# A change to a kernel

A Trainium2 kernel in raw Bass. Each change is traced through the code before it is run; then its result is given, and at the end why.

## The inputs

From the reference program:

~~~python
D_MODEL = 2048
BATCH = 1
SEQ = 256
DEPTH = 2
GRID_W = 64
CTX_LEN = 256
N_MIXERS = 2
N_ATTN = (DEPTH + N_MIXERS - 1) // N_MIXERS
N_CONV = DEPTH // N_MIXERS
DIFF_HEADS = 8
HEAD_DIM = 128
V_HEAD_DIM = 2 * HEAD_DIM
QK_WIDTH = DIFF_HEADS * 2 * HEAD_DIM
V_WIDTH = DIFF_HEADS * V_HEAD_DIM
QKV_WIDTH = 2 * QK_WIDTH + V_WIDTH
ROPE_THETA = 10000.0
Q_BLOCK = 128
CONV_W = 3
D_FF = 5632
N_MOD = 6
EPS = 1e-6
kernel_name = "hybrid_diffattn_shortconv_dit_trunk"
_drawn_inputs = setup_inputs
def setup_inputs(seed: int = 0) -> dict:
    key = jax.random.key(seed)
    ks = jax.random.split(key, 24)
    f32 = jnp.float32
    nrm = lambda k, shape, s: jax.random.normal(k, shape, f32) * s
    d = D_MODEL
    return {
        "x": nrm(ks[0], (BATCH, SEQ, d), 1.0),
        "c": nrm(ks[1], (BATCH, d), 1.0),
        "ctx": nrm(ks[2], (BATCH, CTX_LEN, d), 1.0),
        "c_ctx": nrm(ks[3], (d,), 1.0),
        "w_ada": nrm(ks[4], (DEPTH, d, N_MOD * d), 0.5 * d ** -0.5),
        "b_ada": nrm(ks[5], (DEPTH, N_MOD * d), 0.02),
        "attn_w_qkv": nrm(ks[6], (N_ATTN, d, QKV_WIDTH), d ** -0.5),
        "attn_w_o": nrm(ks[7], (N_ATTN, V_WIDTH, d), V_WIDTH ** -0.5),
        "attn_lambda_q1": nrm(ks[8], (N_ATTN, HEAD_DIM), 0.1),
        "attn_lambda_k1": nrm(ks[9], (N_ATTN, HEAD_DIM), 0.1),
        "attn_lambda_q2": nrm(ks[10], (N_ATTN, HEAD_DIM), 0.1),
        "attn_lambda_k2": nrm(ks[11], (N_ATTN, HEAD_DIM), 0.1),
        "attn_subln_gain": 1.0 + nrm(ks[12], (N_ATTN, V_HEAD_DIM), 0.02),
        "sconv_w_in": nrm(ks[13], (N_CONV, d, 3 * d), d ** -0.5),
        "sconv_conv": nrm(ks[14], (N_CONV, CONV_W, d), CONV_W ** -0.5),
        "sconv_w_out": nrm(ks[15], (N_CONV, d, d), d ** -0.5),
        "ffn_w_up": nrm(ks[16], (DEPTH, d, 2 * D_FF), d ** -0.5),
        "ffn_conv": nrm(ks[17], (DEPTH, CONV_W, 2 * D_FF), CONV_W ** -0.5),
        "ffn_w_down": nrm(ks[18], (DEPTH, D_FF, d), D_FF ** -0.5),
        "final_gain": 1.0 + nrm(ks[19], (d,), 0.02),
    }
def setup_inputs(seed=0):
    import zlib
    import numpy as np
    out = dict(_drawn_inputs(seed))
    spreads = {}
    factors = {'attn_lambda_q1': 5.025,
     'attn_lambda_k1': 6.644,
     'attn_lambda_q2': 5.146,
     'attn_lambda_k2': 4.212,
     'attn_subln_gain': 8.0,
     'final_gain': 2.919}
    for name, (base, spread) in spreads.items():
        noise = np.random.default_rng([zlib.crc32(name.encode()), seed]).standard_normal(out[name].shape)
        drawn = base * np.exp(spread * noise) if base else spread * noise
        out[name] = __import__('jax').numpy.asarray(drawn.astype(out[name].dtype))
    for name, factor in factors.items():
        out[name] = (out[name] * factor).astype(out[name].dtype)
    return out
~~~

## The kernel

This version passes the check below. Parts that the changes do not touch are left out, as marked.

~~~python
import concourse.bass as bass
from concourse import mybir
from contextlib import ExitStack
import math
F32 = mybir.dt.float32
F32R = mybir.dt.float32r
ACT = mybir.ActivationFunctionType
ALU = mybir.AluOpType
AX_X = mybir.AxisListType.X
P = 128
D = 2048
T = 256
KT = D // P
HEADS = 8
QK = 2048
D_FF = 5632
FT = D_FF // P
GRID_W = 64
# ... lines 19 to 26 left out
ADA_COLS = 512
ADA_SLABS = 6 * D // ADA_COLS
ADA_FIRST = 2 * D // ADA_COLS
# ... lines 30 to 33 left out
UNITS, SLABS = {}, {}
_u, _s = V_UNITS, 0
for _name, (_slabs, _units) in PHASES.items():
    UNITS[_name], SLABS[_name] = _u, _s
    _u += _slabs * _units
    _s += _slabs
B0, B1, COND, FGAIN, SUBLN, LAMB = 0, 96, 192, 224, 240, 242
CONV = (246, 246 + 3 * 88 + 3 * 16)
SCONV = 246 + 3 * 88
VECS = 246 + 3 * 88 + 3 * 16 + 3 * 88
# ... lines 44 to 52 stand in the diff
def sums_at(u):
    return ((0,), (1,), (2, 3), (4,), (5,), (6,), (7,), ())[u]
def down_tiles(k):
    return (4 * k, 4) if k < 8 else (32 + 3 * (k - 8), 3)
def program(nc, x, c, ctx_in, c_ctx, w_ada, b_ada, w_qkv, w_o, lq1, lk1, lq2, lk2, subln, w_in, conv_in,
# ... lines 58 to 61 left out
    ada_w = [tiles(w_ada[l]) for l in range(2)]
# ... lines 63 to 65 left out
    with ExitStack() as scope:
        KB = 1024
        start = (nc.sbuf_base + 511) // 512 * 512
        at_x = start
        at_u = at_x + 32 * KB
# ... lines 71 to 77 left out
        def at(name, shape, dt, offset):
            return nc.alloc_sbuf_tensor_at(name, shape, dt, offset=offset)
# ... lines 80 to 99 left out
        ctx_tok = at("ctx_tok", [P, 2, D], F32, at_u + 16 * KB)
        xn_l = at("xn_l", [P, KT, T], F32, at_res)
        xn_c = at("xn_c", [P, KT, T], F32, at_u + 32 * KB)
        early_ring = at("early_ring", [P, 2, 2, ADA_COLS], F32, at_u + 80 * KB)
        early_sum = at("early_sum", [P, ADA_COLS], F32, at_x + 16 * KB)
        start_ring = at("start_ring", [P, 4, 2, ADA_COLS], F32, at_u + 48 * KB)
# ... lines 106 to 111 stand in the diff
        v_rows = at("v_rows", [P, 4, D], F32, at_u)
        k_t = at("k_t", [P, 2 * HEADS, 2 * T], F32, at_u + 32 * KB)
        cs = at("cs", [P, KT, 2 * T], F32R, at_u + 64 * KB)
        attn = at_u + 64 * KB
# ... lines 116 to 135 left out
        ones = little("ones", [P, P])
# ... lines 137 to 142 left out
        vec = little("vec", [P, VECS])
        cond = little("cond", [P, 2, KT])
# ... lines 145 to 162 left out
        ps = scope.enter_context(nc.psum_tensor("ps", [P, 8, 512], F32))
        sem = lambda name: scope.enter_context(nc.semaphore(name))
        vecs_loaded, ident_loaded, x_loaded, ctx_loaded = sem("vecs_loaded"), sem("ident_loaded"), sem("x_loaded"), sem("ctx_loaded")
        vec0_loaded, vec0_turned, vec0_made = sem("vec0_loaded"), sem("vec0_turned"), sem("vec0_made")
        first_full = [sem(f"first_full{n}") for n in range(16)]
        first_used = sem("first_used")
        early_full = [sem("early_full0"), sem("early_full1")]
        v_kept, v_added = sem("v_kept"), sem("v_added")
        rope_loaded = sem("rope_loaded")
        start_full = [sem(f"start_full{n}") for n in range(4)]
        start_used = sem("start_used")
        sums_full = [sem(f"sums_full{n}") for n in range(4)]
        start_step, start_reduced = sem("start_step"), sem("start_reduced")
        ones_made, vecs_turned, vecs_made, plus_one = sem("ones_made"), sem("vecs_turned"), sem("vecs_made"), sem("plus_one")
        cond_made, lam_multiplied, lam_summed, lam_exped, lam_part, lam_made = (
            sem("cond_made"), sem("lam_multiplied"), sem("lam_summed"), sem("lam_exped"), sem("lam_part"), sem("lam_made"))
        rows_squared, rows_var, rows_inv, rows_rstd, rows_normed = (
            sem("rows_squared"), sem("rows_var"), sem("rows_inv"), sem("rows_rstd"), sem("rows_normed"))
        xn_turned, xn_kept, ctx_kept = sem("xn_turned"), sem("xn_kept"), sem("ctx_kept")
        mod_copied, mod_turned, mod_made, h_made, h_hi = (
            sem("mod_copied"), sem("mod_turned"), sem("mod_made"), sem("h_made"), sem("h_hi"))
        raw_full = [sem(f"raw_full{n}") for n in range(RING)]
# ... lines 185 to 190 stand in the diff
        rot_made, rope_part, rope_done = sem("rot_made"), sem("rope_part"), sem("rope_done")
        taps_mid, taps_first, taps_done = sem("taps_mid"), sem("taps_first"), sem("taps_done")
        silu_made, gated, act_hi_made, act_made = sem("silu_made"), sem("gated"), sem("act_hi_made"), sem("act_made")
        gx_made, z_mul, z_hi_made, z_made = sem("gx_made"), sem("z_mul"), sem("z_hi_made"), sem("z_made")
        res_made, sq_made, sq_added = sem("res_made"), sem("sq_made"), sem("sq_added")
        var_made, inv_made, rstd_made, xm_made, xh_made, xh_hi = (
            sem("var_made"), sem("inv_made"), sem("rstd_made"), sem("xm_made"), sem("xh_made"), sem("xh_hi"))
        scores_made, max_made, neg_made, exp_done = sem("scores_made"), sem("max_made"), sem("neg_made"), sem("exp_done")
        sum_inv, lam_scaled, p1_scaled, a_made = sem("sum_inv"), sem("lam_scaled"), sem("p1_scaled"), sem("a_made")
        at_made, at_copied, o_made, o_copied, o_squared = (
            sem("at_made"), sem("at_copied"), sem("o_made"), sem("o_copied"), sem("o_squared"))
        o_var, o_inverted, o_root, o_normed, o_turned, o_gained, o_hi = (
            sem("o_var"), sem("o_inverted"), sem("o_root"), sem("o_normed"), sem("o_turned"), sem("o_gained"), sem("o_hi"))
        xt_turned, xt_kept, xt_loaded = sem("xt_turned"), sem("xt_kept"), sem("xt_loaded")
        fin_gained, fin_turned, fin_kept, fin_stored = sem("fin_gained"), sem("fin_turned"), sem("fin_kept"), sem("fin_stored")
        fin_scaled = [sem("fin_scaled0"), sem("fin_scaled1")]
        block = scope.enter_context(nc.Block())
        def wait(eng, s, n):
            if isinstance(n, int) and n <= 0:
                return
            eng.wait_ge(s, n)
        def first(i, h):
            return isinstance(i, int) and i == 0 and h == 0
        def loop(eng, n, body):
            body(0)
            if n > 1:
                with eng.Fori(1, n) as i:
                    body(i)
        def pair_loop(eng, body):
            body(0)
            body(1)
            with eng.Fori(2, 4) as i:
                body(i)
        def o_loop(eng, body):
            body(1)
# ... lines 226 to 237 stand in the diff
                return ada_w[0][:, 2 * q:2 * q + 2, col:col + ADA_COLS]
            def to_multiply(n):
                g, q = n // 8 + 1, n % 8
                wait(sp, start_used, n - 3)
                sp.dma_start(start_ring[:, n % 4, :, :], ada_rows(q, SH1 * P + g * ADA_COLS)).then_inc(start_full[n % 4], 16)
            def to_sum(n):
                g, q = n // 8 + 1, n % 8
                sp.wait_ge(start_step, 32 if n < 4 else 32 + 4 * (n - 3))
                sp.dma_start(sums_slot(n), ada_rows(q, SC1 * P + g * ADA_COLS)).then_inc(sums_full[n % 4], 16)
            def load(quad, slot, w, tile, n_tiles, col):
                wait(sp, lo_made, 4 * quad + slot - 3)
# ... lines 249 to 251 left out
            def v_unit(n):
                g, slab, k = n // 8, n % 8 // 2, n % 2
                wait(sp, lo_made, n - 3)
                sp.dma_start(wide[:, n % 4, :, :], qkv_w[:, 4 * g + 2 * k:4 * g + 2 * k + 2, slab * VSLAB + 2 * QK:(slab + 1) * VSLAB + 2 * QK]
                             ).then_inc(raw_full[n % 4], 16)
            for q in range(8):
                for b, col in enumerate((SC1, SH1)):
                    sp.dma_start(first_chunk(b, q), ada_rows(q, col * P)).then_inc(first_full[8 * b + q], 16)
# ... lines 260 to 310 left out
        def _(pool):
            nc.gpsimd.memset(ones[:, :], 1.0).then_inc(ones_made, 1)
# ... lines 313 to 322 left out
                          (r[0:88, 5 + n, :], rows(conv_ffn[1, n]))]
            for dst, src in loads:
                pool.dma_start(dst, src).then_inc(vecs_loaded, 16)
            assert len(loads) == 21
            def ada_slab(j, layer, col, slots=ADA_SLOTS):
                for q in range(8):
                    if isinstance(j, int) and q == 0:
                        pool.wait_ge(xs_ready, 8)
                        pool.dma_start(rope_cos[:, :], rope_cos_in).then_inc(rope_loaded, 16)
                        pool.dma_start(rope_sin[:, :], rope_sin_in).then_inc(rope_loaded, 16)
                    wait(pool, ada_step, 16 * j + (2 * q + 2 - 2 * slots))
                    pool.dma_start(ada_slot(q % slots),
                                   ada_w[layer][:, 2 * q:2 * q + 2, bass.ds(col, ADA_COLS)]
                                   ).then_inc(ada_full[q % slots], 16)
            pool.wait_ge(first_used, 8)
            for j in range(ADA_WIDE[0]):
                for q in range(8):
                    wait(pool, ada_step, 16 * j + 2 * q - 2)
                    pool.dma_start(early_ring[:, q % 2, :, :],
                                   ada_w[0][:, 2 * q:2 * q + 2, (ADA_FIRST + j) * ADA_COLS:(ADA_FIRST + j + 1) * ADA_COLS]
                                   ).then_inc(early_full[q % 2], 16)
            wide_slab = lambda j: ada_slab(j, 0, j * ADA_COLS + ADA_FIRST * ADA_COLS, ADA_SLOTS_KV)
            wide_slab(ADA_WIDE[0])
            with pool.Fori(ADA_WIDE[0] + 1, ADA_WIDE[1]) as j:
# ... lines 347 to 356 stand in the diff
            rows = lambda v: v.rearrange("(t p) -> t p", p=P)
            se.dma_start(vec_rows[96:112, 0, :], rows(c[0])).then_inc(vec0_loaded, 16)
            se.dma_start(vec_rows[112:128, 0, :], rows(c_ctx)).then_inc(vec0_loaded, 16)
            se.dma_start(vec_rows[0:96, 0, :], rows(b_ada[0])).then_inc(vec0_loaded, 16)
            se.wait_ge(vec0_made, 1)
            nc.scalar.activation(cond[:, :, :], vec[:, COND:COND + 32].rearrange("p (c k) -> p c k", c=2), ACT.Silu).then_inc(cond_made, 1)
            for n, (loaded, tok) in enumerate(((x_loaded, x_tok), (ctx_loaded, ctx_tok))):
                se.wait_ge(loaded, 16)
                for t in range(2):
                    wait(se, rows_squared, 2 * n + t)
# ... lines 367 to 375 left out
            def copy_rows(g):
# ... lines 377 to 380 left out
                wait(se, mod_turned, g)
# ... lines 382 to 391 left out
            def hi(quad, slot, n_tiles=KU):
                se.wait_ge(raw_full[slot], 16 * quad + 16)
                wait(se, w_used, 4 * quad + slot - 3)
# ... lines 395 to 403 left out
            def keep_v(n):
                slab = n // 2
                se.wait_ge(w_used, n + 1)
                bank = task_bank(n)
                nc.scalar.activation(v_rows[:, 2 * (n % 2):2 * (n % 2) + 2, slab * VSLAB:(slab + 1) * VSLAB], ps[:, bank:bank + 2, :], ACT.Copy
                                     ).then_inc(v_kept, 1)
            for g in range(4):
                for u in range(8):
# ... lines 412 to 421 left out
                    if u == 7 and g < 3:
                        if g == 1:
                            se.wait_ge(ada_reduced, ADA_WIDE[0])
                        modulate(g + 1, 0)
                        modulate(g + 1, 1)
            def copy_a(phase, s, bank, dst, per_slab=4):
                if phase == "o" and isinstance(s, int) and s == 0:
                    se.wait_ge(w_used, UNITS["o"] + O_FIRST.index((0, 3)) + 1)
# ... lines 430 to 532 left out
            def square_o(h, parity):
                for t in range(2):
# ... lines 535 to 537 left out
                    nc.scalar.activation(o_square[:, :], o_rows[:, parity, t, :], ACT.Square,
                                         accum_out=o_sum[:, t, bass.ds(h, 1)]).then_inc(o_squared, 1)
            def root(h):
                se.wait_ge(o_inverted, h + 1)
                nc.scalar.activation(o_rstd[:, :, bass.ds(h, 1)], o_inv[:, :, bass.ds(h, 1)], ACT.Sqrt).then_inc(o_root, 1)
            def gain(h):
# ... lines 544 to 549 left out
                nc.scalar.activation(heads_out[:, bass.ds(2 * h, 2), 0:T], o_feat[:, :, :], ACT.Copy).then_inc(o_hi, 1)
# ... lines 551 to 577 left out
            def keep_x(*parts):
                if parts[0] == 0:
                    se.wait_ge(ada_step, 16 * ADA_WIDE[1])
# ... lines 581 to 604 left out
            se.wait_ge(ada_added, 12)
            def o_pair(i):
                for h in range(2):
                    for k in range(4):
                        hi(2 * i + (UNITS["o"] // 4 + h), k)
                        if isinstance(i, int) and h == 0 and k < 2:
                            res_point(k + 2, "o", 0, 0, RES["o"])
# ... lines 612 to 618 stand in the diff
                                hi(4 * i + (UNITS[phase] // 4 + 2 * p + h), k)
                                if first(i, p + h):
                                    tail(k)
                                elif h == 0:
                                    v_up_point(k, phase, 2 * i + (p - 1), 1)
                                else:
                                    g_point(k, phase, 2 * i + p, 0)
                                    if k == 1 and not first(i, p):
                                        up_hi(phase, 2 * i + (p - 1))
                up_loop(se, phase, four)
            def down(phase, up_phase):
# ... lines 630 to 640 left out
                                    keep_rows(2 * i + (h - 1), 1 - h)
                loop(se, 4, pair)
            def o_tail(k):
                res_point(k, "o", 7, 1, RES["o"])
# ... lines 645 to 651 stand in the diff
                    if k == 2:
                        wait(se, gx_made, j)
                        copy_a("sin", 3 * j, 2 * h, part_a[:, :, :])
                elif which == 1:
                    if k == 2:
                        wait(se, taps_done, j + TAPS["sin"])
                        copy_a("sin", 3 * j + 1, 2 * h, y[:, :, :])
                    if k == 3:
                        se.wait_ge(gx_made, j + 1)
                        wait(se, z_mul, j)
# ... lines 662 to 665 left out
                else:
                    if k == 2:
                        wait(se, z_made, j)
                        copy_a("sin", 3 * j + 2, 2 * h, part_c[:, :, :])
                    if k == 3:
                        se.wait_ge(z_mul, j + 1)
                        nc.scalar.activation(z[:, bass.ds(2 * j, 2), 0:T], part_c[:, :, :], ACT.Copy).then_inc(z_hi_made, 1)
            def sin_six(i):
                for n in range(6):
                    for k in range(4):
                        hi(6 * i + (UNITS["sin"] // 4 + n), k)
# ... lines 677 to 683 stand in the diff
                        else:
                            sin_point(k, 2 * i + n // 3, (n - 1) % 2, n % 3 - 1)
            pair_loop(se, sin_six)
            def so_pair(i):
# ... lines 688 to 694 stand in the diff
                        else:
                            res_point(k, "so", 2 * i + (h - 1), 1 - h, RES["so"])
            loop(se, 4, so_pair)
# ... lines 698 to 704 stand in the diff
            for k in range(4):
                res_point(k, "dn1", 7, 1, RES["dn1"], 12)
            nc.scalar.activation(row_rstd[:, 2:3], row_inv[:, 2:3], ACT.Sqrt)
            keep_rows(7, 1)
# ... lines 709 to 714 left out
        def _(ve):
# ... lines 716 to 727 left out
            nc.vector.tensor_copy(ctx_mod[:, :], vec[:, 0:32]).then_inc(plus_one, 1)
            def norm_rows(n, tok):
                of = slice(2 * n, 2 * n + 2)
                ve.wait_ge(rows_squared, 2 * n + 2)
                nc.vector.tensor_scalar(row_var[:, of], row_sum[:, of], 1.0 / D, EPS, ALU.mult, ALU.add).then_inc(rows_var, 1)
# ... lines 733 to 738 left out
            def turn_kept():
# ... lines 740 to 748 left out
                nc.vector.tensor_tensor(lam_prod[:, :], lam4[:, 0, :], lam4[:, 1, :], ALU.mult).then_inc(lam_multiplied, 1)
# ... lines 750 to 768 left out
            def start_chunk(g, q):
# ... lines 770 to 776 left out
                for t in (2 * q, 2 * q + 1):
                    for m in range(2):
                        w, scalar = rows[:, t % 2, :], cond[:, m, t:t + 1]
                        if t == 0:
                            wait(ve, start_reduced, g)
                            nc.vector.tensor_scalar(start_sum[:, m, :], w, scalar, None, ALU.mult).then_inc(start_step, 1)
                        else:
                            ve.wait_ge(start_step, 32 * g + 2 * t + m - 1)
                            nc.vector.scalar_tensor_tensor(out=start_sum[:, m, :], in0=w, scalar=scalar, in1=start_sum[:, m, :],
                                                           op0=ALU.mult, op1=ALU.add).then_inc(start_step, 1)
# ... lines 787 to 811 left out
            def add_v(n):
                slab = n % 8 // 2
                ve.wait_ge(w_used, n + 1)
                bank = task_bank(n)
                v = v_rows[:, 2 * (n % 2):2 * (n % 2) + 2, slab * VSLAB:(slab + 1) * VSLAB]
                wait(ve, v_added, n - 15)
                nc.vector.tensor_tensor(v, v, ps[:, bank:bank + 2, :], ALU.add).then_inc(v_added, 1)
            def ada_chunk(j, q, sums=ada_sum, buffers=1):
                if isinstance(j, int) and j < ADA_WIDE[0]:
                    ve.wait_ge(early_full[q % 2], 64 * j + 16 * (q // 2 + 1))
                    rows = early_ring[:, q % 2, :, :]
                elif buffers == 2:
                    slot = q % ADA_SLOTS_KV
                    ve.wait_ge(ada_full[slot], 32 * j + 16 * (q // ADA_SLOTS_KV + 1 - 2 * ADA_WIDE[0]))
                    rows = ada_slot(slot)
                else:
                    slot = q % ADA_SLOTS
                    ve.wait_ge(ada_full[slot], 64 * j + 16 * (q // ADA_SLOTS + 1 - 2 * ADA_WIDE[0] - 2 * ADA_WIDE[1]))
                    rows = ada_slot(slot)
                for b in range(2):
                    t = 2 * q + b
                    w, scalar = rows[:, b, :], cond[:, 0, t:t + 1]
                    if t == 0:
                        wait(ve, ada_reduced, j + (1 - buffers))
                        nc.vector.tensor_scalar(sums[:, :], w, scalar, None, ALU.mult).then_inc(ada_step, 1)
                    else:
# ... lines 838 to 846 stand in the diff
                    n = 8 * g + u
                    if n + 2 < V_UNITS:
                        lo((n + 2) // 4, (n + 2) % 4)
                    if n >= 10:
# ... lines 851 to 873 left out
            def ada_in_pair(phase, i, h, k):
                j = 2 * i + ADA_AT[phase]
                sums = (ada_sum, ada_sum_b)[h]
                ada_chunk(j + h, 2 * k, sums, 2)
                ada_chunk(j + h, 2 * k + 1, sums, 2)
                if k == 3:
                    ada_add(j + (h - 1))
            def ada_spread(j, n):
# ... lines 882 to 904 stand in the diff
            two = lambda t: t[:, :].unsqueeze(1).broadcast_to([P, 2, T])
            def rope(r, dst, n_slabs):
                if isinstance(r, int) and r == 0:
# ... lines 908 to 911 left out
                nc.vector.tensor_tensor(rot[:, :, :], rot[:, :, :], two(rope_sin), ALU.mult).then_inc(rope_part, 1)
                ve.wait_ge(rope_part, r + 1)
                nc.vector.tensor_tensor(dst, dst, rot[:, :, :], ALU.add).then_inc(rope_done, 1)
            def k_point(k, s, h):
                if k == 2:
                    kc = k_t[:, bass.ds(2 * s, 2), T:2 * T]
                    ve.wait_ge(ctx_copied, s + 1)
                    nc.vector.tensor_tensor(kc, kc, ps[:, 2:4, T:2 * T], ALU.add).then_inc(ctx_read, 1)
# ... lines 920 to 925 left out
            def res_point(k, phase, s, h, gate):
# ... lines 927 to 935 left out
                if k == 3 and not (isinstance(s, int) and s == 7):
                    n = s + RES[phase]
                    ve.wait_ge(sq_made, n + 1)
                    if isinstance(s, int) and s == 0:
                        nc.vector.tensor_copy(part_b[:, :, :], part_c[:, :, :]).then_inc(sq_added, 1)
                    else:
                        ve.wait_ge(sq_added, n)
                        nc.vector.tensor_tensor(part_b[:, :, :], part_b[:, :, :], part_c[:, :, :], ALU.add).then_inc(sq_added, 1)
            def norm_tail(n_norm):
                ve.wait_ge(sq_added, 8 * (n_norm + 1))
                nc.vector.tensor_scalar(part_c[:, 1, :], ps[:, 7, 0:T], 1.0 / D, EPS, ALU.mult, ALU.add).then_inc(var_made, 1)
# ... lines 947 to 950 left out
                def scaled(n):
                    v = xm[:, bass.ds(2 * n, 2), T:2 * T]
                    nc.vector.tensor_tensor(v, v, rstd, ALU.mult).then_inc(xm_made, 1)
# ... lines 954 to 1110 left out
            def o_pair(i):
                for h in range(2):
                    for k in range(4):
# ... lines 1114 to 1117 left out
                        if n % 3 == 0:
                            ada_chunk(ADA_AT["o"], n // 3)
                        if n == 23:
                            ada_add(ADA_AT["o"])
                        res_point(k, "o", 2 * i + (h - 1), 1 - h, B0 + G1)
# ... lines 1123 to 1129 stand in the diff
                                lo(4 * i + (UNITS[phase] // 4 + 2 * p + h), k)
                                if first(i, p + h):
                                    tail(k)
                                elif h == 0:
                                    v_up_point(k, phase, 2 * i + (p - 1), 1)
                                else:
                                    if not first(i, p):
                                        if k == 0:
                                            gate_pair(phase, 2 * i + (p - 1))
                                        if k == 1:
# ... lines 1140 to 1153 stand in the diff
                    for h in range(2):
# ... lines 1155 to 1161 stand in the diff
                                    gate_pair(up_phase, FT // 2 - 1)
                                if k == 5:
                                    low_pair(up_phase, FT // 2 - 1)
                            else:
# ... lines 1166 to 1173 left out
            def sin_point(k, j, h, which):
# ... lines 1175 to 1177 left out
                if which == 1:
                    if k == 2:
                        add_b(n, 2 * h, y[:, :, :])
                        ve.wait_ge(acc_read, n + 1)
                        nc.vector.tensor_tensor(y[:, :, :], y[:, :, :], part_a[:, :, :], ALU.mult).then_inc(gx_made, 1)
                    if k == 3:
                        taps("sin", j, 0, part_b)
                if which == 2:
                    if k == 2:
                        add_b(n, 2 * h, part_c[:, :, :])
                        ve.wait_ge(acc_read, n + 1)
                        ve.wait_ge(taps_done, j + (TAPS["sin"] + 1))
                        nc.vector.tensor_tensor(part_c[:, :, :], part_c[:, :, :], part_b[:, :, :], ALU.mult).then_inc(z_mul, 1)
# ... lines 1191 to 1194 left out
            def sin_six(i):
                for n in range(6):
                    for k in range(4):
                        lo(6 * i + (UNITS["sin"] // 4 + n), k)
                        if first(i, n):
                            res_point(k, "dn0", 7, 1, B0 + G2)
                            if k == 3:
                                norm_tail(1)
                        elif n % 3 == 0:
# ... lines 1204 to 1211 stand in the diff
                        lo(2 * i + (UNITS["so"] // 4 + h), k)
                        if first(i, h):
# ... lines 1214 to 1227 stand in the diff
                    norm_tail(2)
            up("up1", so_tail)
            down("dn1", "up1", B1 + G2, False)
            for k in range(4):
                res_point(k, "dn1", 7, 1, B1 + G2)
            ve.wait_ge(sq_added, 32)
# ... lines 1234 to 1240 left out
            nc.vector.tensor_scalar(out_tok[:, 0, :], out_tok[:, 0, :], row_rstd[:, 0:1], None, ALU.mult).then_inc(fin_scaled[0], 1)
        @block.tensor
        def _(pe):
            mm = nc.tensor.matmul
# ... lines 1245 to 1249 left out
            def turn_tokens(n, tok):
                pe.wait_ge(rows_normed, 2 * n + 2)
                for i in range(8):
                    if n == 0:
                        wait(pe, xn_kept, i - 1)
# ... lines 1255 to 1277 left out
            def make_mods(g):
                pe.wait_ge(mod_copied, g + 1)
                wait(pe, mod_made, 2 * g)
# ... lines 1281 to 1302 left out
            def v_half(n, g, slab, k):
                task, src = 8 * g + 2 * slab + n, (xs, cs)[n]
                bank, u = task_bank(task), 8 * g + 2 * slab + k
# ... lines 1306 to 1314 left out
                if n == 1:
                    last.then_inc(w_used, 1)
            def ada_reduce(j, sums=ada_sum, bank=6):
                pe.wait_ge(ada_step, 16 * j + 16)
                wait(pe, ada_added, j)
# ... lines 1320 to 1325 stand in the diff
                    task = 8 * g + 2 * slab + n
                    if slab == 0 and k == 0:
                        pe.wait_ge(xs_ready, 2 * g + n + 1)
                    if task == 2:
# ... lines 1330 to 1337 left out
                    if 8 * g + e == 4:
                        pe.wait_ge(lam_multiplied, 1)
                        mm(ps[:, 7, 16:18], ones[:, :], lam_prod[:, :], start=True, stop=True).then_inc(lam_summed, 1)
# ... lines 1341 to 1344 left out
                    if g < 3 and e == 12:
                        if g == 0:
                            pe.wait_ge(lam_exped, 1)
                        if g == 1:
                            pe.wait_ge(ada_added, 2)
# ... lines 1350 to 1352 left out
            def k_unit(i, h, k):
                pe.wait_ge(lo_made, 8 * i + (UNITS["k"] + 4 * h + k + 1))
# ... lines 1355 to 1365 left out
                last.then_inc(w_used, 1)
            def unit(quad, slot, bank, src, tile, n_tiles, is_first, is_last):
# ... lines 1368 to 1375 left out
                last.then_inc(w_used, 1)
            def sum_squares(n_norm):
                pe.wait_ge(sq_added, 8 * n_norm + 7)
# ... lines 1379 to 1383 left out
                last.then_inc(sq_added, 1)
            def k_pair(i):
                for h in range(2):
                    if first(i, h):
                        pe.wait_ge(v_added, 23)
                    else:
                        wait(pe, acc_read, 2 * i + (h - 1))
# ... lines 1391 to 1425 left out
            def attention_point(k, h, parity):
# ... lines 1427 to 1437 left out
                if k == 2:
                    if at(0):
                        wait(pe, o_gained, h - 1)
# ... lines 1441 to 1459 left out
            def turn_x(*parts):
                pe.wait_ge(xt_loaded, 16)
                for n in parts:
                    wait(pe, xt_kept, n - 1)
# ... lines 1464 to 1497 left out
            def narrow(phase, i, src, ready):
                for h in range(2):
                    if first(i, h - 1):
                        pe.wait_ge(acc_read, SLABS[phase])
                    elif not first(i, h):
                        pe.wait_ge(acc_read, 2 * i + (SLABS[phase] + h - 1))
                    for k in range(4):
# ... lines 1505 to 1520 stand in the diff
                            if first(i, g) or first(i, g - 1):
                                pe.wait_ge(acc_read, SLABS[phase])
                            else:
                                pe.wait_ge(acc_read, 4 * i + (SLABS[phase] + g - 1))
                            for k in range(4):
# ... lines 1526 to 1533 stand in the diff
                wait(pe, fin_kept, s - 1)
                for t in range(2):
                    for m in range(2):
# ... lines 1537 to 1558 left out
            def sin_six(i):
                for n in range(6):
                    if first(i, n) or first(i, n - 1):
                        pe.wait_ge(acc_read, SLABS["sin"])
                    else:
                        pe.wait_ge(acc_read, 6 * i + (SLABS["sin"] + n - 1))
                    for k in range(4):
# ... lines 1566 to 1582 stand in the diff
            pe.wait_ge(sq_made, 32)
            for t in range(2):
                for part in (part_b, part_c):
                    for m in range(2):
                        last = mm(ps[:, 6 + t, 0:1], part[:, m, P * t:P * t + P], ones[:, 0:1],
                                  start=(part is part_b and m == 0), stop=(part is part_c and m == 1))
            last.then_inc(sq_added, 1)
# ... lines 1590 to 1601 left out
def _rope_tables(np):
# ... lines 1603 to 1605 left out
    col = np.tile(np.arange(GRID_W, dtype=np.float32), T // GRID_W)
# ... lines 1607 to 1610 left out
def kernel(**inputs):
# ... lines 1612 to 1622 left out
    cos, sin = _rope_tables(_np)
# ... lines 1624 to 1630 left out
~~~

## The check

Each version is built for the chip and then run in the instruction-level simulator with its race detector on. The run must end, and the outputs must be finite and agree with the reference within bounds. A version can fail by a data race, a semaphore race, a deadlock, NaN or inf, wrong values, a read of memory that it has not written, or a refusal by the build. The simulator fills memory that was never written with NaN and refuses most reads of bytes that still belong to an earlier tile. The race detector takes semaphore waits and drains, with what follows from them, as order. Queue order serves between TensorE's matmuls and transposes, except in the row-tile case below; on another engine it does not order a compute instruction's write after an earlier compute instruction's read, whatever the distance. It also counts as data races, when nothing orders them, two engines on one PSUM bank and 32-partition quadrant, reads included; two matmuls from different row tiles of one tiling mode into one bank and quadrant; and two Pool instructions in which different Q7 cores both read or both write the same 16 partitions, the cores being counted from each operand's start partition. A wait on an engine's compute instruction covers its earlier compute instructions. Most reads of SBUF or PSUM bytes last written under another tensor's name are refused, padding included.

## Change 1, to the kernel above

~~~diff
--- before.py
+++ after.py
@@ -44,9 +44,11 @@
 SH1, SC1, G1, SH2, SC2, G2 = (16 * n for n in range(6))
 SC1_1, SH1_1, SC2_1, SH2_1 = 0, 16, 48, 64
 NORMS = ((B0 + SC2, B0 + SH2), (B1 + SC1_1, B1 + SH1_1), (B1 + SC2_1, B1 + SH2_1))
-ADA_AT = {"k": 4, "o": 12, "up0": 13, "dn0": 24, "sin": 28, "so": 34, "up1": 36}
+ADA_AT = {"k": 4, "o": 12, "up0": 13, "dn0": 16}
+BROAD_AT = {"up0": 0, "sin": 2, "up1": 4}
+BROAD_COLS = (SC1 * P, SH1 * P, SC2 * P, SH2 * P, G2 * P)
+BROAD_VECS = (B1 + SC1_1, B1 + SH1_1, B1 + SC2_1, B1 + SH2_1, B1 + G2)
 ADA_WIDE = (2, 12)
-ADA_UP = {"up0": 11, "up1": 4}
 O_FIRST = ((0, 0), (0, 1), (1, 0), (1, 1), (0, 2), (1, 2), (0, 3), (1, 3))
 def task_bank(n):
     return 2 * (n % 3)
@@ -106,6 +108,8 @@
         first_x = at("first_x", [P, 8, 2, ADA_COLS], F32, at_x)
         first_c = at("first_c", [P, 8, 2, ADA_COLS], F32, at_u + 64 * KB)
         vec_rows = at("vec_rows", [P, 8, P], F32, at_hi + 12 * KB)
+        broad_ring = at("broad_ring", [P, 2, D], F32, at_u + 64 * KB)
+        broad_sum = at("broad_sum", [P, D], F32, at_u + 80 * KB)
         mod_rows = at("mod_rows", [2, ADA_COLS], F32, at_ada + 4 * KB)
         start_sum = at("start_sum", [P, 2, ADA_COLS], F32, at_ada)
         squares = at("squares", [P, D], F32, at_lo)
@@ -185,6 +189,8 @@
         hi_made, lo_made, w_used = sem("hi_made"), sem("lo_made"), sem("w_used")
         ada_full = [sem(f"ada_full{n}") for n in range(ADA_SLOTS_KV)]
         ada_step, ada_reduced, ada_added = sem("ada_step"), sem("ada_reduced"), sem("ada_added")
+        broad_full = [sem("broad_full0"), sem("broad_full1")]
+        broad_step, broad_reduced, broad_added = sem("broad_step"), sem("broad_reduced"), sem("broad_added")
         a_copied, acc_read = sem("a_copied"), sem("acc_read")
         ctx_copied, ctx_read = sem("ctx_copied"), sem("ctx_read")
         xs_ready = sem("xs_ready")
@@ -226,12 +232,21 @@
             with eng.Fori(2, 4) as i:
                 body(i)
         def up_loop(eng, phase, body):
-            body(0, True)
-            with eng.Fori(1, ADA_UP[phase]) as i:
-                body(i, True)
-            if ADA_UP[phase] < FT // 4:
-                with eng.Fori(ADA_UP[phase], FT // 4) as i:
-                    body(i, False)
+            body(0)
+            if phase == "up0":
+                with eng.Fori(0, 2) as g:
+                    for third in range(3):
+                        body(3 * g + (third + 1), broad=(g, third))
+                with eng.Fori(7, 10) as i:
+                    body(i, ada=i + (ADA_AT["up0"] - 7))
+                body(10)
+            else:
+                for third in range(3):
+                    body(third + 1, broad=(BROAD_AT["up1"], third))
+                with eng.Fori(4, 11) as i:
+                    body(i)
+        def broad_at(n):
+            return next((t for t in range(16) if t * 5 // 2 == n), None)
         @block.sync
         def _(sp):
             def ada_rows(q, col):
@@ -347,10 +362,24 @@
                 wide_slab(j)
             pool.wait_ge(w_used, UNITS["o"])
             pool.dma_start(x_again[:, :, :], x_rows).then_inc(xt_loaded, 16)
-            for layer, first_slab, end, col in ((0, ADA_WIDE[1], 16, (ADA_FIRST + ADA_WIDE[1]) * ADA_COLS), (1, 16, 20, SC1 * P), (1, 20, 24, 0),
-                                                (1, 24, 28, G1 * P), (1, 28, 32, SC2 * P), (1, 32, 36, SH2 * P), (1, 36, 40, G2 * P)):
+            def broad_slab(b):
+                for t in range(16):
+                    wait(pool, broad_step, 16 * b + t - 1)
+                    pool.dma_start(broad_ring[:, t % 2, :], ada_w[1][:, t, BROAD_COLS[b]:BROAD_COLS[b] + D]).then_inc(broad_full[t % 2], 16)
+            def slabs(layer, first_slab, end, col):
                 with pool.Fori(first_slab, end) as j:
                     ada_slab(j, layer, j * ADA_COLS + (col - first_slab * ADA_COLS))
+            slabs(0, ADA_AT["o"], ADA_AT["o"] + 1, (ADA_FIRST + ADA_AT["o"]) * ADA_COLS)
+            pool.wait_ge(sq_added, 8)
+            broad_slab(0)
+            broad_slab(1)
+            slabs(0, ADA_AT["up0"], ADA_AT["dn0"], (ADA_FIRST + ADA_AT["up0"]) * ADA_COLS)
+            slabs(1, ADA_AT["dn0"], ADA_AT["dn0"] + 4, G1 * P)
+            pool.wait_ge(w_used, UNITS["sin"])
+            broad_slab(2)
+            broad_slab(3)
+            pool.wait_ge(sq_added, 24)
+            broad_slab(4)
         @block.scalar
         def _(se):
             se.dma_start(ident[:, :], ident_in).then_inc(ident_loaded, 16)
@@ -612,7 +641,7 @@
                         res_point(k, "o", 2 * i + (h - 1), 1 - h, RES["o"])
             o_loop(se, o_pair)
             def up(phase, tail):
-                def four(i, ada):
+                def four(i, ada=None, broad=None):
                     for p in range(2):
                         for h in range(2):
                             for k in range(4):
@@ -645,7 +674,7 @@
                 if k == 3:
                     norm_tail(0)
             up("up0", o_tail)
-            se.wait_ge(ada_added, 20)
+            se.wait_ge(broad_added, 1)
             down("dn0", "up0")
             def sin_point(k, j, h, which):
                 if which == 0:
@@ -677,7 +706,7 @@
                         if first(i, n):
                             res_point(k, "dn0", 7, 1, RES["dn0"], 12)
                             if k == 3:
-                                se.wait_ge(ada_added, 24)
+                                se.wait_ge(broad_added, 2)
                                 norm_tail(1)
                         elif n % 3 == 0:
                             sin_point(k, 2 * i + (n // 3 - 1), (n - 1) % 2, 2)
@@ -688,7 +717,7 @@
                 for h in range(2):
                     for k in range(4):
                         if first(i, h - 1) and k == 3:
-                            se.wait_ge(ada_added, 32)
+                            se.wait_ge(broad_added, 3)
                         hi(2 * i + (UNITS["so"] // 4 + h), k)
                         if first(i, h):
                             sin_point(k, 7, 1, 2)
@@ -698,7 +727,7 @@
             def so_tail(k):
                 res_point(k, "so", 7, 1, RES["so"])
                 if k == 3:
-                    se.wait_ge(ada_added, 36)
+                    se.wait_ge(broad_added, 4)
                     norm_tail(2)
             up("up1", so_tail)
             down("dn1", "up1")
@@ -838,9 +867,22 @@
                         ve.wait_ge(ada_step, 16 * j + t)
                         nc.vector.scalar_tensor_tensor(out=sums[:, :], in0=w, scalar=scalar, in1=sums[:, :],
                                                        op0=ALU.mult, op1=ALU.add).then_inc(ada_step, 1)
-            def ada_add(j, bank=6):
+            def broad_chunk(b, t):
+                ve.wait_ge(broad_full[t % 2], 128 * b + 16 * (t // 2 + 1))
+                w, scalar = broad_ring[:, t % 2, :], cond[:, 0, t:t + 1]
+                if t == 0:
+                    nc.vector.tensor_scalar(broad_sum[:, :], w, scalar, None, ALU.mult).then_inc(broad_step, 1)
+                else:
+                    ve.wait_ge(broad_step, 16 * b + t)
+                    nc.vector.scalar_tensor_tensor(out=broad_sum[:, :], in0=w, scalar=scalar, in1=broad_sum[:, :],
+                                                   op0=ALU.mult, op1=ALU.add).then_inc(broad_step, 1)
+            def broad_add(b):
+                ve.wait_ge(broad_reduced, b + 1)
+                v = vec[:, BROAD_VECS[b]:BROAD_VECS[b] + 16] if isinstance(b, int) else vec[:, bass.ds(16 * b + BROAD_VECS[0], 16)]
+                nc.vector.tensor_tensor(v, v, ps[:, 7, 0:16], ALU.add).then_inc(broad_added, 1)
+            def ada_add(j, bank=6, first_vec=4 * ADA_FIRST):
                 ve.wait_ge(ada_reduced, j + 1)
-                v = vec[:, bass.ds(4 * j + 4 * ADA_FIRST, 4)]
+                v = vec[:, bass.ds(4 * j + first_vec, 4)]
                 nc.vector.tensor_tensor(v, v, ps[:, bank, 0:4], ALU.add).then_inc(ada_added, 1)
             for g in range(4):
                 for u in range(8):
@@ -882,23 +924,7 @@
                 if n < 16 and n % 2 == 0:
                     ada_chunk(j, n // 2)
                 if n == 20:
-                    ada_add(j)
-            def ada_two(j, n):
-                if n < 8:
-                    ada_chunk(j, n)
-                if n == 12:
-                    ada_add(j)
-                if 11 <= n < 19:
-                    ada_chunk(j + 1, n - 11)
-                if n == 23:
-                    ada_add(j + 1)
-            def ada_in_24(phase, i, n):
-                if phase == "dn0":
-                    ada_spread(i + ADA_AT[phase], n)
-                elif isinstance(i, int):
-                    ada_two(2 * i + ADA_AT[phase], n)
-                else:
-                    ada_spread(i + (ADA_AT[phase] + 2), n)
+                    ada_add(j, first_vec=B1 + G1 - 4 * ADA_AT["dn0"])
             def add_b(n, bank, dst):
                 ve.wait_ge(a_copied, n + 1)
                 nc.vector.tensor_tensor(dst, dst, ps[:, bank:bank + 2, T:2 * T], ALU.add).then_inc(acc_read, 1)
@@ -1123,7 +1149,7 @@
             for i in range(1, 4):
                 o_pair(i)
             def up(phase, tail):
-                def four(i, ada):
+                def four(i, ada=None, broad=None):
                     for p in range(2):
                         for h in range(2):
                             for k in range(4):
@@ -1140,14 +1166,17 @@
                                             low_pair(phase, 2 * i + (p - 1))
                                     g_point(k, phase, 2 * i + p, 0)
                                 n = 8 * p + 4 * h + k
-                                if ada:
-                                    j = i + ADA_AT[phase]
-                                    if n == 3 and first(i, p + h):
-                                        ada_chunk(j, 2)
-                                    if n < 8 and not (n == 2 and first(i, p + h)):
-                                        ada_chunk(j, n)
+                                if ada is not None:
+                                    if n < 8:
+                                        ada_chunk(ada, n)
                                     if n == 14:
-                                        ada_add(j)
+                                        ada_add(ada)
+                                if broad is not None:
+                                    m = n + 16 * broad[1]
+                                    if broad_at(m) is not None:
+                                        broad_chunk(broad[0], broad_at(m))
+                                    if m == 45:
+                                        broad_add(broad[0])
                 up_loop(ve, phase, four)
             def down(phase, up_phase, gate, ada):
                 def pair(i):
@@ -1155,7 +1184,7 @@
                         for k in range(12):
                             lo(6 * i + (UNITS[phase] // 4 + 3 * h + k // 4), k % 4, down_tiles(k)[1])
                             if ada:
-                                ada_in_24(phase, i, 12 * h + k)
+                                ada_spread(i + ADA_AT["dn0"], 12 * h + k)
                             if first(i, h):
                                 v_up_point(k, up_phase, FT // 2 - 1, 1)
                                 if k == 4:
@@ -1204,8 +1233,13 @@
                             sin_point(k, 2 * i + (n // 3 - 1), (n - 1) % 2, 2)
                         else:
                             sin_point(k, 2 * i + n // 3, (n - 1) % 2, n % 3 - 1)
-                        ada_in_24("sin", i, 4 * n + k)
-            pair_loop(ve, sin_six)
+                        m, b = 24 * (i % 2) + 4 * n + k, BROAD_AT["sin"] + i // 2
+                        if broad_at(m - 4) is not None:
+                            broad_chunk(b, broad_at(m - 4))
+                        if m == 47:
+                            broad_add(b)
+            for i in range(4):
+                sin_six(i)
             def so_pair(i):
                 for h in range(2):
                     for k in range(4):
@@ -1214,14 +1248,7 @@
                             sin_point(k, 7, 1, 2)
                         else:
                             res_point(k, "so", 2 * i + (h - 1), 1 - h, B1 + G1)
-                        n = 8 * i + 4 * h + k
-                        if n in (16, 31):
-                            ada_add(ADA_AT["so"] + n // 31)
-                        for q in range(16):
-                            if q % 8 * 13 // 8 + 16 * (q // 8) == n:
-                                ada_chunk(ADA_AT["so"] + q // 8, q % 8)
-            for i in range(4):
-                so_pair(i)
+            loop(ve, 4, so_pair)
             def so_tail(k):
                 res_point(k, "so", 7, 1, B1 + G1)
                 if k == 3:
@@ -1320,6 +1347,11 @@
                 for t in range(4):
                     last = mm(ps[:, bank, t:t + 1], sums[:, P * t:P * t + P], ones[:, 0:1], start=True, stop=True)
                 last.then_inc(ada_reduced, 1)
+            def broad_reduce(b):
+                pe.wait_ge(broad_step, 16 * b + 16)
+                for t in range(16):
+                    last = mm(ps[:, 7, t:t + 1], broad_sum[:, P * t:P * t + P], ones[:, 0:1], start=True, stop=True)
+                last.then_inc(broad_reduced, 1)
             for g in range(4):
                 for e in range(16):
                     slab, n, k = e // 4, e % 4 // 2, e % 2
@@ -1505,16 +1537,13 @@
                         if first(i, h):
                             ready(k)
                         unit(2 * i + (UNITS[phase] // 4 + h), k, 2 * h, src, 4 * k, 4, k == 0, k == 3)
-                        n = 8 * i + 4 * h + k
-                        if phase == "o" and n == 8 + 22:
+                        if phase == "o" and i == 3 and 4 * h + k == 6:
                             ada_reduce(ADA_AT["o"])
-                        if phase == "so" and n in (13, 29):
-                            ada_reduce(ADA_AT["so"] + n // 29)
             for i in range(1, 4):
                 narrow("o", i, heads_out, None)
             def up(phase, n_ready, n_norm):
                 sum_squares(n_norm)
-                def four(i, ada):
+                def four(i, ada=None, broad=None):
                     for p in range(2):
                         for h in range(2):
                             g = 2 * p + h
@@ -1526,8 +1555,10 @@
                                 if first(i, g):
                                     pe.wait_ge(xs_ready, n_ready + 2 * (k + 1))
                                 unit(4 * i + (UNITS[phase] // 4 + g), k, 2 * h, xs, 4 * k, 4, k == 0, k == 3)
-                                if ada and 4 * g + k == 8:
-                                    ada_reduce(i + ADA_AT[phase])
+                                if ada is not None and 4 * g + k == 8:
+                                    ada_reduce(ada)
+                                if broad is not None and 16 * broad[1] + 4 * g + k == 39:
+                                    broad_reduce(broad[0])
                 up_loop(pe, phase, four)
             def turn_rows(s, h):
                 pe.wait_ge(fin_gained, s + 1)
@@ -1566,17 +1597,15 @@
                         if first(i, n):
                             pe.wait_ge(xs_ready, 24 + 2 * (k + 1))
                         unit(6 * i + (UNITS["sin"] // 4 + n), k, 2 * (n % 2), xs, 4 * k, 4, k == 0, k == 3)
-                        if isinstance(i, int) and 4 * n + k == 7:
-                            ada_reduce(2 * i + ADA_AT["sin"])
-                        if 4 * n + k == 18:
-                            ada_reduce(2 * i + (ADA_AT["sin"] + 1) if isinstance(i, int) else i + (ADA_AT["sin"] + 2))
-            pair_loop(pe, sin_six)
+                        if 24 * (i % 2) + 4 * n + k == 43:
+                            broad_reduce(BROAD_AT["sin"] + i // 2)
+            for i in range(4):
+                sin_six(i)
             def z_ready(k):
                 pe.wait_ge(z_made, 8 if k == 3 else 7)
                 if k == 0:
                     pe.wait_ge(acc_read, SLABS["so"] - 1)
-            for i in range(4):
-                narrow("so", i, z, z_ready)
+            loop(pe, 4, lambda i: narrow("so", i, z, z_ready))
             up("up1", 32, 2)
             down("dn1", False)
             pe.wait_ge(sq_added, 31)
~~~

### Trace

1. Hunks in order.
- Constants: `ADA_AT` shrinks to k 4, o 12, up0 13, dn0 16; `BROAD_AT`, `BROAD_COLS`, `BROAD_VECS` are new; `ADA_UP` goes.
- SBUF: `broad_ring` [P,2,2048] at at_u+64K (16 KiB) and `broad_sum` [P,2048] at at_u+80K (8 KiB).
- Five semaphores: `broad_full` x2, `broad_step`, `broad_reduced`, `broad_added`.
- `up_loop` is reshaped; `broad_at` is new.
- Pool: `broad_slab`, `slabs`, new waits on `sq_added` and `w_used`.
- Scalar: waits move from `ada_added` to `broad_added`.
- Vector: `broad_chunk`, `broad_add`, `first_vec`; `ada_two` and `ada_in_24` go; `up`, `down`, `sin_six`, `so_pair` change.
- Tensor: `broad_reduce` to bank 7; `narrow`, `up`, `sin_six`, so loop change.

2. Columns and vec places. Before, j gave `vec[4*j+32]`: j=16 gives 96=B1 with SC1, j=20 gives 112 with SH1, j=24 gives 128 with G1, j=28 gives 144 with SC2, j=32 gives 160 with SH2, j=36 gives 176 with G2. Now `BROAD_VECS` is 96, 112, 144, 160, 176, with columns SC1, SH1, SC2, SH2, G2: the same pairing. Symbolic b in up0 takes 16*b+96, giving 96 and 112. In dn0 `first_vec=B1+G1-4*16` = 64, and j=16..19 gives 128..140. The weight column is j*512+(G1*P-16*512), starting at G1*P. Layer 0 j=12..15 gives 80..95, its G2. All six vectors of layer 1 are covered once.

3. Trips of `up_loop`. up0: 0; then 3*g+third+1 = 1,2,3,4,5,6; then 7,8,9; then 10. That is 11 = FT//4. ada = i+6 = 13,14,15. up1: 0; 1,2,3; 4..10. All three shown callers use signatures with both keyword arguments. Integer trips other than 0 cannot satisfy `first`, so they take the general branches.

4. Ring. `broad_at` gives positions 0,2,5,7,10,12,15,17,20,22,25,27,30,32,35,37 for t=0..15. Pool waits `broad_step >= 16*b+t-1`. For t=2, b=0 that is 1, chunk 0 finished, the last reader of slot 0. For b=1,t=0 it is 15, chunk 14 finished; t=1 is 16, chunk 15. Values -1 and 0 return early on empty slots. Vector waits `128*b + 16*(t//2+1)`: each slot gets 8 DMAs per slab, 128. For b=1,t=0: 144, the ninth DMA. The next DMA on a slot is issued only after the former was consumed, so no two DMAs in flight share one semaphore, the hazard the Trainium skill describes in its DMA page.

5. Accumulator. t>0 waits `broad_step >= 16*b+t`, the preceding chunk's completion. Can t==0 of the next slab overwrite `broad_sum` while TensorE reads it? It carries no wait of its own, but `broad_add(b)` on the same queue waited `broad_reduced >= b+1`, put on the last of 16 matmuls, which covers the earlier ones. In up0 the add is at m=45, before m=0 of the next g. In sin it is at m=47, before m=4 of i=2. Closed.

6. Cycles over three engines. In up the last chunk is at m=37, the reduce after unit 39, the add at 45. The reduce's wait needs Vector only up to position 37, and the add's wait at 45 needs TensorE only past 39. In sin: last chunk at m=41, reduce at 43, add at 47. Pool must have reached each slab: slabs 0 and 1 follow `sq_added >= 8`, TensorE's own increment at up0's `sum_squares(0)`, before unit 0 of up0. Slabs 2 and 3 follow `w_used >= UNITS["sin"]`, all units through dn0, after Vector consumed ada 16..19. Slab 4 follows `sq_added >= 24`, given in `sum_squares(2)` ahead of up1. Vector first needs it at i=1. No cycle. The eighth and 24th increments come from TensorE after it waited 7 and 23, so these waits are met by one increment.

7. ada counts. The semaphore value at j=12, q=0 is 64*12+16*(1-28) = 336 = 320+16; j=2..11 left ten times 32 = 320, and the slabs 12,13,...,19 are consecutive in Pool, Vector and TensorE. `ada_reduce` for 12 was at n=30; now `i == 3 and 4*h + k == 6`, the same place. up0: chunks at n 0..7, reduce at 8, add at 14. dn0: `ada_spread` adds at n=20; TensorE's reduce there stands in omitted lines which are unchanged and cannot be traced.

8. Bank 7. Before, it held `sum_squares`, read by `norm_tail` as `ps[:, 7, 0:T]`. Does `broad_reduce` meet that read? It waits `broad_step` of a chunk issued on Vector after `norm_tail` of trip 0, and a wait on an engine's compute instruction covers its earlier compute instructions. In sin, `norm_tail(1)` is at i=0 n=0 k=3, while the first chunk is m=4. Reverse way: `sum_squares(n)` waits Vector's `sq_added`, issued after every prior `broad_add`. The final squares wait `sq_added >= 31` too. Each of the 16 matmuls has start=True; per the PSUM page of the Trainium skill this clears bits, not data, so columns 0..14 survive. Main accumulators are in banks 0..3, so no open group is cut.

9. SBUF region at_u+64K..88K. The offset of the FFN activation is in omitted lines. If it begins at at_u with 2 KiB per tile, tile 32 falls on `broad_ring` and tile 40 on `broad_sum`. Tiles 4*i mean tile 32 is written at i=8; broad use in up0 ends at i=6, in up1 at i=3. The activation writers follow Vector's later gating and TensorE's later `w_used`, so they are ordered after the last readers. Slab 2 starts only after all dn0 matmuls. At slab 0, the o phase's matmuls precede TensorE's eighth `sq_added`. The place of z during sin is not printed; nothing printed puts it above at_u+64K. Every broad byte is written under its own name before its read.

10. Scalar waits. `ada_added >= 20` meant SC1 of layer 1; `broad_added >= 1` is the same vector. 24 becomes 2 (SH1), 32 becomes 3 (SC2), 36 becomes 4 (SH2). Slab 2 is added at sin i=1, slab 3 at i=3, before so and its tail need them. Is layer 0 G2 then still ordered for Vector's dn0 reads, since the old wait covered ada 15 too? `ada_add(15)` is at i=9. Through trip 10 TensorE waits later `lo_made` increments from Vector, Scalar waits `w_used`, and Vector waits `a_copied`; that chain covers it. G1 of layer 1 (dn0) is likewise followed by a whole phase, sin, and G2 of layer 1 (up1) by trips 4 to 10 of up1.

11. so as a loop. Trip 0 stays integer, so `first`, `z_ready` and the s=0 `tensor_copy` branch hold. Trips 1..3 use `2*i+(h-1)`, legal in the register form that `unit` and `acc_read` waits use in up. In Python range(4), sin yields the same counts as Scalar's `pair_loop`. Operands: [P,2048] fp32 SBUF with a [P,1] scalar, stationary 128 columns, output [128,1]: legal. `slabs(0, 12, 13)` is a one-trip `Fori`, with ordinary meaning.

12. Weighing. No printed line yields a fault. The riskiest new access is the DMA into `broad_ring` over shared bytes at at_u+64K; `pool.wait_ge(sq_added, 8)`, `pool.wait_ge(w_used, UNITS["sin"])` and the end of broad use at i=6 close it as far as the layout is visible. The remaining doubt is the unprinted offsets. The forecast is that it passes.

Verdict before the run: it passes the check (chance of passing: 80 in 100).

### Result

The version failed with a data race.

~~~text
RaceCondition: Single-core race (core 0)
READ(rope_cos_87) without proper synchronization with prior op WRITE(rope_cos_87) that updates rope_loaded to 48, but this READ only waited on rope_loaded >= 32. The prior op is SDMA packets on SWDGE queue 0 (qPoolDynamic) engines 0,1,2,3,4,5,6,7,8,9,10,11,12,13,14,15 (#120 on engine 0).
Prior Instruction I-1125 :  PL DMACopy wait:S[xs_ready]>=8 out=[dt.float32@rope_cos_87_set:[[256, 128], [1, 256]]] in=[dt.float32@in_rope_cos_dram_set:[[256, 128], [1, 256]]] queue=qPoolDynamic mode=Copy oob_is_err=True cce_op=AluOpType.bypass single_packet=False ant_dge_precooked=False  update:S[rope_loaded]+=16
Current Instruction I-7479 : DVE TensorTensor wait:S[acc_read]>=16 out=[dt.float32@q_head_79_set+512:[[1024, 128], [1, 512]]] in=[dt.float32@y_qk_85_set:[[512, 128], [1, 512]], dt.float32@rope_cos_87_set:[[256, 128], [0, 2], [1, 256]]] op=AluOpType.mult 
~~~

## Trying a fix

The message names `rope_cos` being written by a Pool DMA that takes `rope_loaded` to 48, while Vector's rope multiply (I-7479) waited only for 32. One load of `rope_cos` and `rope_sin` gives 32, so 48 is a second load. Both stand in `ada_slab` under `isinstance(j, int) and q == 0`, meant for `wide_slab(ADA_WIDE[0])`, j = 2. The change adds `slabs(0, ADA_AT["o"], ADA_AT["o"] + 1, ...)`, `Fori(12, 13)`. The repeated load implies that this one-trip loop hands over a plain integer 12; the other Pool loops have several trips. Raising the Vector wait would only tie it to a needless reload. The repair must load the tables once, at j = 2. Naming that slab in the guard does so whichever form one trip takes.

~~~diff
--- before.py
+++ after.py
@@ -342,5 +342,5 @@
             def ada_slab(j, layer, col, slots=ADA_SLOTS):
                 for q in range(8):
-                    if isinstance(j, int) and q == 0:
+                    if isinstance(j, int) and j == ADA_WIDE[0] and q == 0:
                         pool.wait_ge(xs_ready, 8)
                         pool.dma_start(rope_cos[:, :], rope_cos_in).then_inc(rope_loaded, 16)
~~~

Slab 2 still loads both tables, so `rope_loaded` ends at 32, the count Vector waits for, and slab 12 only issues its eight weight DMAs. Their `ada_step` and `ada_full` counts do not change. The guard brings no new wait or space. What remains is what the early stop may have hidden: the unprinted layout behind `broad_ring` and `broad_sum` in up0, sin and up1, and the first run of the broad slabs. Passing is likelier than not. Chance of passing: 77 in 100.

The patched version passed the check.

The run confirms that limiting the guard to j = 2 removes the late reload; the patched version was not run on a chip. It cures the fault, adds no order and gives up no part of the change. It does not test what a one-trip `Fori` yields anywhere else. No other printed place needs mending. "Raising the Vector wait would only tie it to a needless reload" is too mild: Pool issues the reload behind `w_used >= UNITS["o"]`, so a deadlock is likely.

## Why change 1 failed

A type test on a loop variable tells the first trip from the others only while the loop yields a symbolic value. The runs bear out that a one-trip `Fori` hands its body a Python integer. Before the change the loop over these slabs ran from 12 to 16, so its j was symbolic and the guard stayed shut.

On a chip the reported pair would likely do no harm: both loads copy the same `rope_cos_in` to the same place, and the printed uses only read the table. The ordering is nevertheless absent, as the Trainium skill's DMA page requires the full completion count.

The trace in hindsight. Step 11 went wrong: "`slabs(0, 12, 13)` is a one-trip `Fori`, with ordinary meaning". It assumed the loop variable stays symbolic and never followed it into the body. No step followed the guard in `ada_slab`, which tests `isinstance(j, int) and q == 0` and then issues two DMAs into `rope_cos` and `rope_sin`. For j=12, steps 2 and 7 checked only its place in `vec`, its `ada_full` count and the place of its reduce. Step 12's "No printed line yields a fault" was therefore wrong as well: the guard and both DMAs are printed.

The printed code gave the question: a guard that really means "the first wide slab" is keyed on the type of j, and the change is the first to run this function in a loop of exactly one trip. Asking what `rope_loaded` would reach if j were a plain 12 gives 64, against readers that need 32.

The ring, accumulator, bank 7 and wait counts of steps 4 to 10 are not contradicted: the patched version passes with those lines unchanged.

To carry over. When a change narrows a builder loop to one trip, check every `isinstance(j, int)` guard in its body as if j were a plain integer, and recount each semaphore and DMA behind it.
